# Readiness waits for the split activation halves in the shared projection routine of the tensor queue

A Trainium2 kernel in raw Bass, reviewed for correctness before it was run.

## The reference

~~~python
import math
import jax, jax.numpy as jnp
from jax import lax
import numpy as np
D_MODEL = 1024
BATCH = 1
SEQ = 256
DEPTH = 2
HEAD_DIM = 64
N_HEADS_DIFF = 4
N_HEADS_DIL = 6
N_HEADS_MOBA = 6
N_HEADS_MIX = N_HEADS_DIFF + N_HEADS_DIL + N_HEADS_MOBA
MIX_WIDTH = N_HEADS_MIX * HEAD_DIM
DIFF_HALF = HEAD_DIM // 2
ROPE_THETA = 500000.0
ROPE_FRACTION = 4
DILATED_PAIRS = ((128, 1), (512, 4), (2048, 16))
MOBA_BLOCK = 256
MOBA_TOPK = 3
MOBA_Q_CHUNK = 64
Q_BLOCK = 128
MEM_LEN = 256
N_HEADS_MEM = 4
MEM_WIDTH = N_HEADS_MEM * HEAD_DIM
D_FF = -(-(8 * D_MODEL) // (3 * 256)) * 256
EPS = 1e-6
kernel_name = "hymba_style_diff_dilated_moba_hybrid"
def rms_norm(x, w):
    xf = x.astype(jnp.float32)
    y = xf * lax.rsqrt(jnp.mean(xf * xf, axis=-1, keepdims=True) + EPS)
    return (y * w.astype(jnp.float32)).astype(x.dtype)
def rotary(x, positions, rot_dim):
    half = rot_dim // 2
    inv_freq = ROPE_THETA ** (-jnp.arange(half, dtype=jnp.float32) / half)
    ang = positions.astype(jnp.float32)[..., None] * inv_freq
    cos = jnp.cos(ang)[:, :, None, :]
    sin = jnp.sin(ang)[:, :, None, :]
    xr = x[..., :rot_dim].astype(jnp.float32)
    x1, x2 = xr[..., :half], xr[..., half:]
    rot = jnp.concatenate([x1 * cos - x2 * sin, x2 * cos + x1 * sin], axis=-1).astype(x.dtype)
    return jnp.concatenate([rot, x[..., rot_dim:]], axis=-1)
def diff_qk_prep(t, gain, positions):
    B, S, H, _ = t.shape
    t = t.reshape(B, S, 2 * H, DIFF_HALF)
    t = rotary(rms_norm(t, gain), positions, DIFF_HALF // ROPE_FRACTION)
    return t.reshape(B, S, H, 2, DIFF_HALF)
def diff_attention(q1, q2, k1, k2, v, lam):
    B, S, H, Dh = q1.shape
    scale = Dh ** -0.5
    key_idx = jnp.arange(S)
    def one_block(start):
        qs1 = lax.dynamic_slice_in_dim(q1, start, Q_BLOCK, axis=1)
        qs2 = lax.dynamic_slice_in_dim(q2, start, Q_BLOCK, axis=1)
        q_idx = start + jnp.arange(Q_BLOCK)
        mask = (key_idx[None, :] <= q_idx[:, None])[None, None]
        s1 = jnp.einsum('bqhd,bkhd->bhqk', qs1, k1, preferred_element_type=jnp.float32) * scale
        s2 = jnp.einsum('bqhd,bkhd->bhqk', qs2, k2, preferred_element_type=jnp.float32) * scale
        p1 = jax.nn.softmax(jnp.where(mask, s1, -jnp.inf), axis=-1)
        p2 = jax.nn.softmax(jnp.where(mask, s2, -jnp.inf), axis=-1)
        p = (p1 - lam * p2).astype(v.dtype)
        return jnp.einsum('bhqk,bkhd->bqhd', p, v)
    out = lax.map(one_block, jnp.arange(S // Q_BLOCK) * Q_BLOCK)
    return jnp.moveaxis(out, 0, 1).reshape(B, S, H, v.shape[-1])
def dilated_branch(q, k, v, window, dilation):
    B, S, H, D = q.shape
    W = window // dilation
    unit = dilation * W
    Sp = -(-S // unit) * unit
    nc = Sp // unit
    pad = Sp - S
    def to_blocks(t):
        t = jnp.pad(t, ((0, 0), (0, pad), (0, 0), (0, 0)))
        return t.reshape(B, nc, W, dilation, H, D)
    def with_prev(t):
        prev = jnp.pad(t, ((0, 0), (1, 0), (0, 0), (0, 0), (0, 0), (0, 0)))[:, :-1]
        return jnp.concatenate([prev, t], axis=2)
    qb = to_blocks(q)
    kw = with_prev(to_blocks(k))
    vw = with_prev(to_blocks(v))
    s = jnp.einsum('bcirhd,bcjrhd->bcrhij', qb, kw, preferred_element_type=jnp.float32) * (D ** -0.5)
    m_q = jnp.arange(nc)[:, None, None] * W + jnp.arange(W)[None, :, None]
    m_k = jnp.arange(nc)[:, None, None] * W + jnp.arange(2 * W)[None, None, :] - W
    delta = m_q - m_k
    valid = (delta >= 0) & (delta <= W) & (m_k >= 0)
    s = jnp.where(valid[None, :, None, None, :, :], s, -jnp.inf)
    lse = jax.nn.logsumexp(s, axis=-1)
    p = jnp.exp(s - lse[..., None]).astype(v.dtype)
    o = jnp.einsum('bcrhij,bcjrhd->bcirhd', p, vw).reshape(B, Sp, H, D)[:, :S]
    lse = jnp.transpose(lse, (0, 1, 4, 2, 3)).reshape(B, Sp, H)[:, :S]
    return o, lse
def dilated_mixture(q, k, v):
    outs, lses = [], []
    for window, dilation in DILATED_PAIRS:
        o, lse = dilated_branch(q, k, v, window, dilation)
        outs.append(o)
        lses.append(lse)
    w = jax.nn.softmax(jnp.stack(lses, axis=0), axis=0)
    o = jnp.sum(w[..., None] * jnp.stack(outs, axis=0).astype(jnp.float32), axis=0)
    return o.astype(v.dtype)
def moba_attention(q, k, v):
    B, S, H, D = q.shape
    scale = D ** -0.5
    Sp = -(-S // MOBA_BLOCK) * MOBA_BLOCK
    nblk = Sp // MOBA_BLOCK
    n_sel = min(MOBA_TOPK, nblk)
    pad = Sp - S
    kp = jnp.pad(k, ((0, 0), (0, pad), (0, 0), (0, 0)))
    vp = jnp.pad(v, ((0, 0), (0, pad), (0, 0), (0, 0)))
    kbt = kp.reshape(B, nblk, MOBA_BLOCK, H, D).transpose(0, 1, 3, 2, 4)
    vbt = vp.reshape(B, nblk, MOBA_BLOCK, H, D).transpose(0, 1, 3, 2, 4)
    k_mean = jnp.mean(kbt.astype(jnp.float32), axis=3)
    b_idx = jnp.arange(B)[:, None, None, None]
    h_idx = jnp.arange(H)[None, None, :, None]
    blk_ids = jnp.arange(nblk)
    def one_chunk(start):
        qs = lax.dynamic_slice_in_dim(q, start, MOBA_Q_CHUNK, axis=1)
        q_pos = start + jnp.arange(MOBA_Q_CHUNK)
        own = start // MOBA_BLOCK
        gate = jnp.einsum('bqhd,bnhd->bqhn', qs.astype(jnp.float32), k_mean)
        gate = jnp.where(blk_ids < own, gate, -jnp.inf)
        _, sel = lax.top_k(gate, n_sel)
        sel_valid = sel < own
        ks = kbt[b_idx, sel, h_idx]
        vs = vbt[b_idx, sel, h_idx]
        s_sel = jnp.einsum('bqhd,bqhnkd->bqhnk', qs, ks, preferred_element_type=jnp.float32) * scale
        s_sel = jnp.where(sel_valid[..., None], s_sel, -jnp.inf).reshape(B, MOBA_Q_CHUNK, H, n_sel * MOBA_BLOCK)
        k_own = lax.dynamic_slice_in_dim(kp, own * MOBA_BLOCK, MOBA_BLOCK, axis=1)
        v_own = lax.dynamic_slice_in_dim(vp, own * MOBA_BLOCK, MOBA_BLOCK, axis=1)
        own_pos = own * MOBA_BLOCK + jnp.arange(MOBA_BLOCK)
        s_own = jnp.einsum('bqhd,bkhd->bqhk', qs, k_own, preferred_element_type=jnp.float32) * scale
        s_own = jnp.where((own_pos[None, :] <= q_pos[:, None])[None, :, None, :], s_own, -jnp.inf)
        p = jax.nn.softmax(jnp.concatenate([s_sel, s_own], axis=-1), axis=-1).astype(v.dtype)
        p_sel = p[..., :n_sel * MOBA_BLOCK].reshape(B, MOBA_Q_CHUNK, H, n_sel, MOBA_BLOCK)
        p_own = p[..., n_sel * MOBA_BLOCK:]
        return (jnp.einsum('bqhnk,bqhnkd->bqhd', p_sel, vs)
                + jnp.einsum('bqhk,bkhd->bqhd', p_own, v_own))
    out = lax.map(one_chunk, jnp.arange(S // MOBA_Q_CHUNK) * MOBA_Q_CHUNK)
    return jnp.moveaxis(out, 0, 1).reshape(B, S, H, D)
def memory_cross_attention(h, mem_n, w_q, w_kv, w_o, q_gain, k_gain):
    B, S, _ = h.shape
    M = mem_n.shape[1]
    q = rms_norm((h @ w_q).reshape(B, S, N_HEADS_MEM, HEAD_DIM), q_gain)
    kv = (mem_n @ w_kv).reshape(B, M, 2, N_HEADS_MEM, HEAD_DIM)
    k = rms_norm(kv[:, :, 0], k_gain)
    v = kv[:, :, 1]
    s = jnp.einsum('bshd,bmhd->bhsm', q, k, preferred_element_type=jnp.float32) * (HEAD_DIM ** -0.5)
    p = jax.nn.softmax(s, axis=-1).astype(v.dtype)
    o = jnp.einsum('bhsm,bmhd->bshd', p, v).reshape(B, S, MEM_WIDTH)
    return o @ w_o
def swiglu(h, w_gate_up, w_down):
    gu = h @ w_gate_up
    g, u = gu[..., :D_FF], gu[..., D_FF:]
    return (jax.nn.silu(g) * u) @ w_down
def setup_inputs(seed: int = 0) -> dict:
    key = jax.random.key(seed)
    ks = iter(jax.random.split(key, 40))
    def nrm(shape, scale):
        return jax.random.normal(next(ks), shape, dtype=jnp.float32) * scale
    def gain(shape):
        return 1.0 + nrm(shape, 0.02)
    L = DEPTH
    return {
        "x": nrm((BATCH, SEQ, D_MODEL), 1.0),
        "mem": nrm((BATCH, MEM_LEN, D_MODEL), 1.0),
        "positions": jnp.broadcast_to(jnp.arange(SEQ, dtype=jnp.int32)[None, :], (BATCH, SEQ)),
        "norm_mix": gain((L, D_MODEL)),
        "w_in": nrm((L, D_MODEL, 3 * MIX_WIDTH), D_MODEL ** -0.5),
        "qn_diff": gain((L, DIFF_HALF)),
        "kn_diff": gain((L, DIFF_HALF)),
        "lambda_q1": nrm((L, DIFF_HALF), 0.1),
        "lambda_k1": nrm((L, DIFF_HALF), 0.1),
        "lambda_q2": nrm((L, DIFF_HALF), 0.1),
        "lambda_k2": nrm((L, DIFF_HALF), 0.1),
        "subln_diff": gain((L, HEAD_DIM)),
        "qn_dil": gain((L, HEAD_DIM)),
        "kn_dil": gain((L, HEAD_DIM)),
        "qn_moba": gain((L, HEAD_DIM)),
        "kn_moba": gain((L, HEAD_DIM)),
        "w_out": nrm((L, MIX_WIDTH, D_MODEL), MIX_WIDTH ** -0.5),
        "norm_cross": gain((L, D_MODEL)),
        "norm_mem": gain((L, D_MODEL)),
        "w_mq": nrm((L, D_MODEL, MEM_WIDTH), D_MODEL ** -0.5),
        "w_mkv": nrm((L, D_MODEL, 2 * MEM_WIDTH), D_MODEL ** -0.5),
        "qn_mem": gain((L, HEAD_DIM)),
        "kn_mem": gain((L, HEAD_DIM)),
        "w_mo": nrm((L, MEM_WIDTH, D_MODEL), MEM_WIDTH ** -0.5),
        "norm_ffn": gain((L, D_MODEL)),
        "w_gate_up": nrm((L, D_MODEL, 2 * D_FF), D_MODEL ** -0.5),
        "w_down": nrm((L, D_FF, D_MODEL), D_FF ** -0.5),
    }
def reference(x, mem, positions, norm_mix, w_in, qn_diff, kn_diff, lambda_q1, lambda_k1,
              lambda_q2, lambda_k2, subln_diff, qn_dil, kn_dil, qn_moba, kn_moba, w_out,
              norm_cross, norm_mem, w_mq, w_mkv, qn_mem, kn_mem, w_mo, norm_ffn,
              w_gate_up, w_down):
    B, S, _ = x.shape
    a_end = N_HEADS_DIFF
    b_end = N_HEADS_DIFF + N_HEADS_DIL
    rot = HEAD_DIM // ROPE_FRACTION
    for l in range(DEPTH):
        h = rms_norm(x, norm_mix[l])
        qkv = (h @ w_in[l]).reshape(B, S, 3, N_HEADS_MIX, HEAD_DIM)
        q, k, v = qkv[:, :, 0], qkv[:, :, 1], qkv[:, :, 2]
        lam_init = 0.8 - 0.6 * math.exp(-0.3 * l)
        lam = (jnp.exp(jnp.sum(lambda_q1[l].astype(jnp.float32) * lambda_k1[l].astype(jnp.float32)))
               - jnp.exp(jnp.sum(lambda_q2[l].astype(jnp.float32) * lambda_k2[l].astype(jnp.float32)))
               + lam_init)
        qa = diff_qk_prep(q[:, :, :a_end], qn_diff[l], positions)
        ka = diff_qk_prep(k[:, :, :a_end], kn_diff[l], positions)
        o_a = diff_attention(qa[:, :, :, 0], qa[:, :, :, 1], ka[:, :, :, 0], ka[:, :, :, 1],
                             v[:, :, :a_end], lam)
        o_a = rms_norm(o_a, subln_diff[l]) * (1.0 - lam_init)
        qb = rotary(rms_norm(q[:, :, a_end:b_end], qn_dil[l]), positions, rot)
        kb = rotary(rms_norm(k[:, :, a_end:b_end], kn_dil[l]), positions, rot)
        o_b = dilated_mixture(qb, kb, v[:, :, a_end:b_end])
        qc = rotary(rms_norm(q[:, :, b_end:], qn_moba[l]), positions, rot)
        kc = rotary(rms_norm(k[:, :, b_end:], kn_moba[l]), positions, rot)
        o_c = moba_attention(qc, kc, v[:, :, b_end:])
        mix = jnp.concatenate([o_a, o_b.astype(o_a.dtype), o_c.astype(o_a.dtype)], axis=2)
        x = x + mix.reshape(B, S, MIX_WIDTH) @ w_out[l]
        x = x + memory_cross_attention(rms_norm(x, norm_cross[l]), rms_norm(mem, norm_mem[l]),
                                       w_mq[l], w_mkv[l], w_mo[l], qn_mem[l], kn_mem[l])
        x = x + swiglu(rms_norm(x, norm_ffn[l]), w_gate_up[l], w_down[l])
    return x
_drawn_inputs = setup_inputs
def setup_inputs(seed=0):
    import zlib
    import numpy as np
    out = dict(_drawn_inputs(seed))
    spreads = {}
    factors = {'norm_mix': 2.747,
     'qn_diff': 6.413,
     'kn_diff': 6.077,
     'lambda_q1': 8.0,
     'subln_diff': 4.376,
     'qn_dil': 8.0,
     'kn_dil': 8.0,
     'qn_moba': 8.0,
     'kn_moba': 8.0,
     'norm_cross': 8.0,
     'norm_mem': 8.0,
     'qn_mem': 8.0,
     'kn_mem': 8.0,
     'norm_ffn': 2.97}
    for name, (base, spread) in spreads.items():
        noise = np.random.default_rng([zlib.crc32(name.encode()), seed]).standard_normal(out[name].shape)
        drawn = base * np.exp(spread * noise) if base else spread * noise
        out[name] = __import__('jax').numpy.asarray(drawn.astype(out[name].dtype))
    for name, factor in factors.items():
        out[name] = (out[name] * factor).astype(out[name].dtype)
    return out
~~~

## The kernel before

This version failed with a data race:

~~~text
RaceCondition: Single-core race (core 0)
READ(thi) without proper synchronization with prior op WRITE(thi) which is Activation instruction #98, but this READ is only synchronized with Activation instructions through #96.
Prior Instruction I-579 : ACT Activation wait:S[t_ps]>=6 out=[dt.float32r@thi_set+1024:[[2048, 128], [1, 1024]]] in=[dt.float32@ps_set+1024:[[4096, 128], [1, 1024]], 0, 1, 0] func=ActivationFunctionType.Copy  update:S[t_hi]++1
Current Instruction I-3049 :  PE Matmult wait:S[lo_done1]>=6 out=[dt.float32@ps_set+3072:[[4096, 128], [1, 512]]] in=[dt.float32r@whi1_set:[[2048, 128], [1, 512]], dt.float32r@thi_set+1024:[[2048, 128], [1, 128]]] start_tensor_calc=False stop_tensor_calc=False tile_size=(128, 128) tile_position=(0, 0) 
~~~

Parts that the change does not touch are left out, as marked.

~~~python
import math
from contextlib import ExitStack
import numpy as np
import concourse.bass as bass
from concourse import mybir
P = 128
F32 = mybir.dt.float32
F32R = mybir.dt.float32r
I32 = mybir.dt.int32
ALU = mybir.AluOpType
ACT = mybir.ActivationFunctionType
AX_X = mybir.AxisListType.X
D = 1024
SEQ = 256
DEPTH = 2
HD = 64
HEADS = 16
DIFF, DIL, MOBA = 4, 6, 6
MEM_HEADS = 4
MEM_W = MEM_HEADS * HD
FF = 2816
EPS = 1e-6
THETA = 500000.0
T = SEQ // P
KC = D // P
HALF = KC // 2
NCHUNK = 3 * D // 512
FCH = FF // P
PAIRS = FCH // 2
RING = 3
U_QKV, U_MKV, U_OUT, U_MQ, U_MO, U_FFN = 0, 12, 14, 18, 20, 21
UNITS = U_FFN + 3 * PAIRS
FILLS = UNITS // RING
assert UNITS % RING == 0 and U_FFN % RING == 0
B_MIX, B_MEM, B_HEADS, B_CROSS, B_FFN = range(5)
BUILDS = 5
SOFTMAXES = [(h, (h % 2) * HD + a * 32, 32) for h in range(DIFF) for a in range(2)]
SOFTMAXES += [(h, (h % 2) * HD, HD) for h in range(DIFF, HEADS)]
NS = len(SOFTMAXES)
LAST_OF = [max(n for n in range(NS) if SOFTMAXES[n][0] == h) for h in range(HEADS)]
NEG = -1.0e30
GROUPS = 2 * DIFF + DIL + MOBA
ROT = ((2 * DIFF, 32, 4, 0, 0), (DIL + MOBA, 64, 8, DIFF * HD, 4))
NFREQ = 12
# ... lines 45 to 49 left out
def trunk(nc, x, mem, positions, w, gains, consts, out):
    with ExitStack() as ctx:
        def sb(name, shape, dt=F32):
            return ctx.enter_context(nc.sbuf_tensor(name, shape, dt))
        def signal(name, per_layer=1):
            return Signal(ctx.enter_context(nc.semaphore(name)), per_layer)
# ... lines 56 to 60 left out
        thi = sb("thi", [P, KC, SEQ], F32R)
        tlo = sb("tlo", [P, KC, SEQ], F32R)
        qkv = sb("qkv", [P, T, 3 * D])
        qT = sb("qT", [P, KC, SEQ])
# ... lines 65 to 113 left out
        ps = ctx.enter_context(nc.psum_tensor("ps", [P, 8, 512], F32))
# ... lines 115 to 143 left out
        t_ps = signal("t_ps", 2 * BUILDS)
        t_hi = signal("t_hi", 2 * BUILDS)
        t_lo = signal("t_lo", 2 * BUILDS)
        proj_out = signal("proj_out", NCHUNK)
        mkv_out = signal("mkv_out", 1)
# ... lines 149 to 198 left out
        def _(sp):
# ... lines 200 to 202 left out
            def load(layer, u, src, pair=0):
                s = u % RING
                if layer or u >= RING:
                    sp.wait_ge(hi_done[s].sem, hi_done[s].at(layer, fill(u, pair)))
                    sp.wait_ge(lo_done[s].sem, lo_done[s].at(layer, fill(u, pair)))
                for dst, part in src:
                    sp.dma_start(dst, part).then_inc(raw_in[s].sem, 16)
            def view(u, k):
                return raw[u % RING][:].rearrange("p (k n) -> p k n", k=k)
# ... lines 212 to 246 left out
        def _(pool):
# ... lines 248 to 261 left out
            for layer in range(DEPTH):
# ... lines 263 to 268 left out
                pool.wait_ge(s_gain.sem, s_gain.at(layer, 16 * 5))
                pool.wait_ge(t_ps.sem, t_ps.at(layer, 2 * B_MIX + 2))
                if layer + 1 < DEPTH:
                    pool.dma_start(g_mix[:], gains["norm_mix"][layer + 1:layer + 2, :].to_broadcast((P, D)))\
# ... lines 273 to 277 left out
                for t in range(T):
                    ins = pool.tensor_scalar(xn[:, t, :], xn[:, t, :], mem_r[:, t:t + 1], None, ALU.mult)
                link(ins)
                pool.tensor_tensor(xn[:], xn[:], g_mem[:].unsqueeze(1).to_broadcast((P, T, D)), ALU.mult)\
                    .then_inc(xm_ready.sem, 1)
                for part in range(2):
                    y = qkv[:, :, part * D:(part + 1) * D]
                    pool.wait_ge(scaled.sem, scaled.at(layer, part + 1))
                    if layer == 0 and part == 0:
                        pool.wait_ge(s_sin.sem, 1)
                    link(pool.tensor_tensor(y, y, g_qk[part][:].unsqueeze(1).to_broadcast((P, T, D)), ALU.mult))
                    for n, (groups, width, half, col, tab) in enumerate(ROT):
                        v = y[:, :, col:col + groups * width].rearrange("p t (g w) -> p t g w", w=width)
# ... lines 291 to 307 left out
        def _(act):
# ... lines 309 to 318 left out
            def build_hi(layer, b, h, bank):
                act.wait_ge(t_ps.sem, t_ps.at(layer, 2 * b + h + 1))
                act.activation(half_of(thi, h), banks(bank, bank + 2), ACT.Copy).then_inc(t_hi.sem, 1)
            def squares_of_x(layer, n):
                if layer == 0 and n == 0:
                    for h in range(2):
                        act.wait_ge(s_x[h].sem, 16)
# ... lines 326 to 333 left out
            for layer in range(DEPTH):
                for h in range(2):
                    build_hi(layer, B_MIX, h, 2 * h)
                if layer:
                    act.wait_ge(x_new.sem, x_new.at(layer, 0))
# ... lines 339 to 347 left out
                for c in range(NCHUNK):
# ... lines 349 to 358 left out
                    if c in (1, 3):
                        part = c // 2
                        act.wait_ge(proj_out.sem, proj_out.at(layer, c + 1))
                        if part:
                            act.wait_ge(scaled.sem, scaled.at(layer, part))
                        act.activation(sq[:], qkv[:, :, part * D:(part + 1) * D], ACT.Square)\
                            .then_inc(sqr.sem, 1)
                    split_hi(layer, 2 * c + 4)
                    if layer == 0 and c == 0:
                        act.wait_ge(s_cs.sem, 1)
                        act.activation(cs[:], ang[:], ACT.Sin).then_inc(s_sin.sem, 1)
# ... lines 370 to 402 left out
                split_hi(layer, 16)
                build_hi(layer, B_HEADS, 0, 0)
                split_hi(layer, 17)
                build_hi(layer, B_HEADS, 1, 2)
                split_hi(layer, 18)
                split_hi(layer, 19)
                split_hi(layer, 20)
                for h in range(2):
                    build_hi(layer, B_CROSS, h, 2 * h)
                squares_of_x(layer, 1)
                act.wait_ge(kmT_ps.sem, kmT_ps.at(layer, 1))
# ... lines 414 to 460 left out
        def _(dve):
# ... lines 462 to 471 left out
            def rsqrt(n):
                v, h, y, t = (a[:, 0:n] for a in (nv, nh, ny, nt))
                dve.tensor_scalar(h, v, -0.5, None, ALU.mult)
                link(dve.tensor_scalar(y.bitcast(I32), v.bitcast(I32), -0.5, 1597463007.0, ALU.mult, ALU.add))
                for _ in range(3):
# ... lines 477 to 486 left out
            def gain_x(gain, h):
                cols = slice(512 * h, 512 * h + 512)
                dve.tensor_tensor(xn[:, :, cols], xs[:, :, cols], gain[:, cols].unsqueeze(1).to_broadcast((P, T, 512)),
                                  ALU.mult).then_inc(xn_ready.sem, 1)
            def build_lo(layer, b, h, bank):
                dve.wait_ge(t_hi.sem, t_hi.at(layer, 2 * b + h + 1))
                dve.tensor_tensor(half_of(tlo, h), banks(bank, bank + 2), half_of(thi, h).bitcast(F32), ALU.subtract)\
                   .then_inc(t_lo.sem, 1)
            def by_head(a, heads):
                return a.rearrange("p t (h d) -> p t h d", h=heads)
# ... lines 497 to 504 left out
            def every_head(gain, heads):
                return gain.unsqueeze(1).unsqueeze(1).to_broadcast((P, T, heads, HD))
            def add_to_x(layer, units, first_bank, gain, scale=None):
                for c in range(2):
                    cols = slice(512 * c, 512 * c + 512)
                    dve.wait_ge(used[units[c][0] % RING].sem, used_after(layer, *units[c]))
                    b = first_bank[c]
                    if scale is None:
                        ins = dve.tensor_tensor(xs[:, :, cols], ps[:, b:b + 2, :], xs[:, :, cols], ALU.add)
                    else:
                        for t in range(T):
                            ins = dve.scalar_tensor_tensor(xs[:, t, cols], ps[:, b + t, :], scale[:, t:t + 1],
                                                           xs[:, t, cols], ALU.mult, ALU.add)
                    if c == 0:
                        if gain is not None:
                            link(ins)
                            gain_x(gain, 0)
                    else:
                        ins.then_inc(x_new.sem, 1)
                        x_news[0] += 1
                        if gain is not None:
                            dve.wait_ge(x_new.sem, x_news[0])
                            gain_x(gain, 1)
# ... lines 528 to 535 left out
            def tables():
# ... lines 537 to 540 left out
                for t in range(T):
                    for i in range(2):
                        ins = dve.tensor_scalar(ang[:, i, t, :], freqs, pos_f[:, t:t + 1], None, ALU.mult)
                link(ins)
                magic = 12582912.0
                for i, quarter in ((0, 0.25), (1, 0.0)):
                    ins = dve.tensor_scalar(turns[:, i], ang[:, i], 1.0 / (2.0 * math.pi), quarter, ALU.mult, ALU.add)
                link(ins)
                link(dve.tensor_scalar(turns[:], turns[:], magic, None, ALU.add))
                link(dve.tensor_scalar(turns[:], turns[:], -magic, None, ALU.add))
                for c in TWO_PI:
                    link(dve.scalar_tensor_tensor(ang[:].rearrange("p i t f -> p (i t f)"),
                                                  turns[:].rearrange("p i t f -> p (i t f)"), -c,
                                                  ang[:].rearrange("p i t f -> p (i t f)"), ALU.mult, ALU.add))
                link(dve.tensor_scalar(ang[:, 0], ang[:, 0], math.pi / 2, None, ALU.add))
                dve.tensor_scalar(ang[:], ang[:], 3.1415925, -3.1415925, ALU.min, ALU.max).then_inc(s_cs.sem, 1)
                for i in range(2):
# ... lines 558 to 560 left out
                for l in range(DEPTH):
                    ins = dve.tensor_scalar(g_sub[:, l, :], g_sub[:, l, :], 1.0 - lam_init(l), None, ALU.mult)
                    dve.tensor_tensor(g_km[:, l, :], g_km[:, l, :], g_qm[:, l, :], ALU.mult)
                ins = dve.memset(nt[:, 0:32], 0.0)
# ... lines 565 to 567 left out
                for l in range(DEPTH):
                    ins = dve.tensor_scalar(neg_lam[:, l:l + 1], neg_lam[:, l:l + 1], -lam_init(l), None, ALU.add)
                link(ins)
            for layer in range(DEPTH):
                for h in range(2):
                    build_lo(layer, B_MIX, h, 2 * h)
                roots_of_x(layer, 0)
                split_lo(layer, 2)
                if layer == 0:
# ... lines 577 to 579 left out
                    dve.tensor_copy(mem_r[:], ny[:, 0:T]).then_inc(s_memr.sem, 1)
                def scale_qk(part):
                    y = qkv[:, :, part * D:(part + 1) * D]
                    dve.wait_ge(sqr.sem, sqr.at(layer, part + 1))
                    link(dve.tensor_reduce(g32[:], sq[:].rearrange("p (t g w) -> p t g w", t=T, w=32), AX_X, ALU.add))
                    v = nv[:, 0:T * GROUPS].rearrange("p (t g) -> p t g", t=T)
# ... lines 586 to 596 left out
                for c in range(NCHUNK):
# ... lines 598 to 602 left out
                    if c < 5:
                        split_lo(layer, 2 * c + 4)
                    if layer == 0 and c == 0:
                        tables()
                    if c == 4:
# ... lines 608 to 611 left out
                def mask_max(n):
# ... lines 613 to 621 left out
                    dve.wait_ge(masked.sem, masked.at(layer, n + 1))
                    dve.tensor_scalar(nm[:, n, :], mx[:, n, :], -float(rows) ** -0.5, None, ALU.mult)\
                       .then_inc(nmax.sem, 1)
                def combine(h):
# ... lines 626 to 651 left out
                for n in range(NS + 3):
                    if n < NS:
                        mask_max(n)
                    for h in range(HEADS):
                        if h < DIFF and LAST_OF[h] + 1 == n:
                            combine(h)
                        if h % 2 and LAST_OF[h] + 2 == n:
                            probT_out(h)
                    if n in MEM_BUILD_AT:
# ... lines 661 to 670 left out
                heads_out(1).then_inc(xn_ready.sem, 1)
                build_lo(layer, B_HEADS, 0, 0)
                build_lo(layer, B_HEADS, 1, 2)
                dve.wait_ge(mkv_out.sem, mkv_out.at(layer, 1))
                y = by_head(kvm[:, :, 0:MEM_W], MEM_HEADS)
# ... lines 676 to 682 left out
                for h in range(2):
                    build_lo(layer, B_CROSS, h, 2 * h)
                roots_of_x(layer, 1)
                split_lo(layer, 20)
# ... lines 687 to 691 left out
                link(dve.tensor_reduce(nh[:, 0:8], squares, AX_X, ALU.add))
                link(dve.tensor_scalar(nt[:, 0:8], nh[:, 0:8], 1.0 / HD, None, ALU.mult))
                for t in range(T):
                    ins = dve.tensor_scalar(nv[:, 4 * t:4 * t + 4], nt[:, 4 * t:4 * t + 4], nm[:, NS - 1, t:t + 1],
# ... lines 696 to 723 left out
                dve.wait_ge(om_hi.sem, om_hi.at(layer, 1))
                dve.tensor_tensor(tlo[:, 0:2, :].rearrange("p k n -> p (k n)"), ps[:, 7, :],
                                  thi[:, 0:2, :].rearrange("p k n -> p (k n)").bitcast(F32), ALU.subtract)\
                   .then_inc(om_lo.sem, 1)
# ... lines 728 to 734 left out
                for t in range(T):
                    ins = dve.tensor_scalar(rs_diag[:, t * P:(t + 1) * P], ident, rs[:, 2, t:t + 1], None, ALU.mult)
                ins.then_inc(diag_ready.sem, 1)
                dve.wait_ge(row_ps.sem, row_ps.at(layer, 1))
                dve.tensor_copy(rs_row, ps[:, 2, 0:SEQ]).then_inc(row_out.sem, 1)
                dve.wait_ge(row_out.sem, row_out.at(layer, 1))
                def gate_step(pair, b):
                    dve.wait_ge(used[(U_FFN + b) % RING].sem, used_after(layer, U_FFN + b, pair))
                    if not_first(pair):
                        dve.wait_ge(silu_done.sem, silu_done.at(layer, pair * 2 + b - 1))
                    dve.tensor_tensor(gate_n[b], ps[:, b, 0:256], rs_row, ALU.mult).then_inc(gate_done.sem, 1)
                def glu_step(pair, b):
                    f = pair * 2 + b
                    dve.wait_ge(silu_done.sem, silu_done.at(layer, f + 1))
                    dve.tensor_tensor(act_f[b], ps[:, b, 256:512], silu_g[b], ALU.mult).then_inc(glu.sem, 1)
                    dve.wait_ge(glu.sem, glu.at(layer, f + 1))
                    if not_first(pair):
                        if b == 0:
                            dve.wait_ge(down_even.sem, down_even.at(layer, pair))
                        else:
                            dve.wait_ge(used[(U_FFN + 2) % RING].sem, used_after(layer, U_FFN + 2, pair - 1))
                    dve.tensor_copy(ahi[b][:], act_f[b]).then_inc(act_hi.sem, 1)
                    dve.wait_ge(act_hi.sem, act_hi.at(layer, f + 1))
                    dve.tensor_tensor(alo[b][:], act_f[b], ahi[b][:].bitcast(F32), ALU.subtract)\
                       .then_inc(act_lo.sem, 1)
                gate_step(0, 0)
                glu_step(0, 0)
                split_lo(layer, U_FFN, 1)
                split_lo(layer, U_FFN + 2, 0)
                gate_step(0, 1)
                glu_step(0, 1)
                split_lo(layer, U_FFN + 1, 1)
                with dve.Fori(1, PAIRS - 1) as i:
                    gate_step(i, 0)
                    glu_step(i, 0)
                    split_lo(layer, U_FFN, i + 1)
                    split_lo(layer, U_FFN + 2, i)
                    gate_step(i, 1)
                    glu_step(i, 1)
                    split_lo(layer, U_FFN + 1, i + 1)
                gate_step(PAIRS - 1, 0)
                glu_step(PAIRS - 1, 0)
                if layer + 1 < DEPTH:
                    split_lo(layer + 1, 0)
                split_lo(layer, U_FFN + 2, PAIRS - 1)
                gate_step(PAIRS - 1, 1)
                glu_step(PAIRS - 1, 1)
                if layer + 1 < DEPTH:
                    split_lo(layer + 1, 1)
                    dve.wait_ge(s_gmix.sem, s_gmix.at(layer, 16))
                add_to_x(layer, [(U_FFN + 2, PAIRS - 1)] * 2, (4, 6), g_mix if layer + 1 < DEPTH else None, rs[:, 2, :])
        @block.tensor
        def _(pe):
            def build(layer, b, h, bank, src):
                for k in range(4 * h, 4 * h + 4):
                    for t in range(T):
                        a = (k - 4 * h) * SEQ + t * P
                        ins = pe.transpose(ps[:, bank + a // 512, a % 512:a % 512 + P],
                                           src[:, t, k * P:(k + 1) * P], ident)
                ins.then_inc(t_ps.sem, 1)
            def build_of_x(layer, b):
                for h in range(2):
                    pe.wait_ge(xn_ready.sem, xn_ready.at(layer, XN_OF[b] + h + 1))
                    build(layer, b, h, 2 * h, xn)
            def with_unit(layer, u, chunks, cols, acc, k0, first, last, lo_of=None):
                s = u % RING
                pe.wait_ge(lo_done[s].sem, lo_done[s].at(layer, fill(u) + 1))
                n = min(cols, 512)
                for part in (thi, tlo):
                    if part is tlo and lo_of is not None:
                        pe.wait_ge(t_lo.sem, t_lo.at(layer, lo_of))
                    for k in range(chunks):
                        for t in range(T):
                            for c in range(cols // n):
                                a = k * cols + c * n
                                x_t = part[:, k0 + k, t * P:(t + 1) * P]
                                end = last and k == chunks - 1
                                if part is thi:
                                    pe.matmul(acc(t, c), x_t, whi[s][:, a:a + n], start=first and k == 0, stop=False)
                                    pe.matmul(acc(t, c), x_t, wlo[s][:, a:a + n], start=False, stop=False)
                                else:
                                    ins = pe.matmul(acc(t, c), x_t, whi[s][:, a:a + n], start=False, stop=end)
                ins.then_inc(used[s].sem, 1)
            pe.wait_ge(s_table.sem, 16)
            for layer in range(DEPTH):
                build_of_x(layer, B_MIX)
                def transpose_qk(part, half, bank):
                    for j in range(4 * half, 4 * half + 4):
                        for t in range(T):
                            a = (j % 4) * SEQ + t * P
                            ins = pe.transpose(ps[:, bank + a // 512, a % 512:a % 512 + P],
                                               qkv[:, t, part * D + j * P:part * D + (j + 1) * P], ident)
                    ins.then_inc(qkT_ps.sem, 1)
                for c in range(NCHUNK):
                    if c >= 2:
                        pe.wait_ge(proj_out.sem, proj_out.at(layer, c - 1))
                    if c == 5:
                        pe.wait_ge(roped.sem, roped.at(layer, 1))
                        for half in range(2):
                            transpose_qk(0, half, 2 * half)
                    def acc(t, _):
                        return ps[:, 4 + 2 * (c % 2) + t, :]
                    for h in range(2):
                        if c == 0:
                            pe.wait_ge(t_hi.sem, t_hi.at(layer, 2 * B_MIX + h + 1))
                        with_unit(layer, U_QKV + 2 * c + h, 4, 512, acc, 4 * h, h == 0, h == 1,
                                  2 * B_MIX + h + 1 if c == 0 else None)
                pe.wait_ge(roped.sem, roped.at(layer, 2))
                pe.wait_ge(qkT_act.sem, qkT_act.at(layer, 1))
                pe.wait_ge(qkT_dve.sem, qkT_dve.at(layer, 1))
                for half in range(2):
                    transpose_qk(1, half, 2 * half)
                def score(n):
                    h, base, rows = SOFTMAXES[n]
                    if n >= 2:
                        pe.wait_ge(masked.sem, masked.at(layer, n - 1))
                    j = h // 2
                    q, k = qT[base:base + rows, j, :], kT[base:base + rows, j, :]
                    pe.matmul(ps[:, n % 2, 0:P], q[:, 0:P], k[:, 0:P], start=True, stop=True)
                    pe.matmul(ps[:, n % 2, P:3 * P], q[:, P:2 * P], k, start=True, stop=True)\
                      .then_inc(scores.sem, 1)
                def transpose_p(m):
                    n = 2 * m if m < DIFF else m + DIFF
                    if m < DIFF:
                        pe.wait_ge(combined.sem, combined.at(layer, m + 1))
                    else:
                        pe.wait_ge(probs.sem, probs.at(layer, n + 1))
                    if m >= 2:
                        if m % 2:
                            pe.wait_ge(pT_dve.sem, pT_dve.at(layer, m // 2))
                        else:
                            pe.wait_ge(pT_act.sem, pT_act.at(layer, m // 2))
                    for b in range(3):
                        ins = pe.transpose(ps[:, 2 + m % 2, b * P:(b + 1) * P], prob[n % 4][:, b * P:(b + 1) * P], ident)
                    ins.then_inc(pT_ps.sem, 1)
                def weigh_v(m):
                    if m % 2:
                        pe.wait_ge(pT_dve.sem, pT_dve.at(layer, m // 2 + 1))
                    else:
                        pe.wait_ge(pT_act.sem, pT_act.at(layer, m // 2 + 1))
                    if m == 8:
                        pe.wait_ge(o_read.sem, o_read.at(layer, 1))
                    p = probT[m % 3]
                    a = (m % 8) * HD
                    v = qkv[:, :, 2 * D + m * HD:2 * D + (m + 1) * HD]
                    pe.matmul(ps[:, 4, a:a + HD], p[:, 0:P], v[:, 0, :], start=True, stop=True)
                    pe.matmul(ps[:, 5, a:a + HD], p[:, P:2 * P], v[:, 0, :], start=True, stop=False)
                    pe.matmul(ps[:, 5, a:a + HD], p[:, 2 * P:3 * P], v[:, 1, :], start=False, stop=True)\
                      .then_inc(pv.sem, 1)
                def mem_piece(i):
                    k, t = i // 2, i % 2
                    u = U_MKV + k // 4
                    s = u % RING
                    if i % 8 == 0:
                        pe.wait_ge(lo_done[s].sem, lo_done[s].at(layer, fill(u) + 1))
                    if i == 0:
                        pe.wait_ge(t_lo.sem, t_lo.at(layer, 2 * B_MEM + 2))
                    cols = slice((k % 4) * 512, (k % 4) * 512 + 512)
                    tok = slice(t * P, (t + 1) * P)
                    acc = ps[:, 6 + t, :]
                    pe.matmul(acc, thi[:, k, tok], whi[s][:, cols], start=(k == 0), stop=False)
                    pe.matmul(acc, thi[:, k, tok], wlo[s][:, cols], start=False, stop=False)
                    ins = pe.matmul(acc, tlo[:, k, tok], whi[s][:, cols], start=False, stop=(k == KC - 1))
                    if i % 8 == 7:
                        ins.then_inc(used[s].sem, 1)
                pe.wait_ge(qkT_act.sem, qkT_act.at(layer, 2))
                pe.wait_ge(qkT_dve.sem, qkT_dve.at(layer, 2))
                for n in range(NS + 5):
                    if n < NS:
                        score(n)
                    if n in MEM_TRANSPOSE_AT:
                        h = MEM_TRANSPOSE_AT.index(n)
                        if h == 0:
                            pe.wait_ge(xm_ready.sem, xm_ready.at(layer, 1))
                            pe.wait_ge(proj_out.sem, proj_out.at(layer, NCHUNK))
                        else:
                            pe.wait_ge(t_lo.sem, t_lo.at(layer, 2 * B_MEM + 1))
                        build(layer, B_MEM, h, 6, xn)
                    if MEM_PIECES_FROM <= n < MEM_PIECES_FROM + 16:
                        mem_piece(n - MEM_PIECES_FROM)
                    for m in range(HEADS):
                        if LAST_OF[m] + 2 == n:
                            transpose_p(m)
                        if LAST_OF[m] + (3 if m < 8 else 4) == n:
                            weigh_v(m)
                def out_acc(c):
                    return lambda t, _: ps[:, (6, 4)[c] + t, :]
                pe.wait_ge(xn_ready.sem, xn_ready.at(layer, 3))
                pe.wait_ge(masked.sem, masked.at(layer, NS))
                build(layer, B_HEADS, 0, 0, xn)
                pe.wait_ge(t_hi.sem, t_hi.at(layer, 2 * B_HEADS + 1))
                pe.wait_ge(mkv_out.sem, mkv_out.at(layer, 1))
                with_unit(layer, U_OUT, 4, 512, out_acc(0), 0, True, False, 2 * B_HEADS + 1)
                pe.wait_ge(xn_ready.sem, xn_ready.at(layer, 4))
                pe.wait_ge(pT_dve.sem, pT_dve.at(layer, HEADS // 2))
                build(layer, B_HEADS, 1, 2, xn)
                with_unit(layer, U_OUT + 1, 4, 512, out_acc(1), 0, True, False)
                with_unit(layer, U_OUT + 2, 4, 512, out_acc(0), 4, False, True, 2 * B_HEADS + 2)
                with_unit(layer, U_OUT + 3, 4, 512, out_acc(1), 4, False, True)
                def transpose_small(src, bank, sig):
                    for j in range(2):
                        for t in range(T):
                            a = j * SEQ + t * P
                            ins = pe.transpose(ps[:, bank, a:a + P], src[:, t, j * P:(j + 1) * P], ident)
                    ins.then_inc(sig.sem, 1)
                build_of_x(layer, B_CROSS)
                pe.wait_ge(km_ready.sem, km_ready.at(layer, 1))
                transpose_small(kvm, 6, kmT_ps)
                for h in range(2):
                    pe.wait_ge(t_hi.sem, t_hi.at(layer, 2 * B_CROSS + h + 1))
                    with_unit(layer, U_MQ + h, 4, MEM_W, lambda t, _: ps[:, 4 + t, 0:MEM_W], 4 * h, h == 0, h == 1,
                              2 * B_CROSS + h + 1)
                pe.wait_ge(mq_out.sem, mq_out.at(layer, 1))
                transpose_small(qm, 7, qmT_ps)
                pe.wait_ge(kmT_out.sem, kmT_out.at(layer, 1))
                pe.wait_ge(qmT_out.sem, qmT_out.at(layer, 1))
                def mem_transpose_p(g):
                    pe.wait_ge(m_probs.sem, m_probs.at(layer, g + 1))
                    if g >= 2:
                        pe.wait_ge(m_pT.sem, m_pT.at(layer, g - 1))
                    for t in range(T):
                        for k in range(T):
                            a = k * SEQ + t * P
                            ins = pe.transpose(ps[:, 5 + g % 2, a:a + P],
                                               prob[g][:, 256 * t + k * P:256 * t + (k + 1) * P], ident)
                    ins.then_inc(m_pT_ps.sem, 1)
                def mem_weigh_v(g):
                    pe.wait_ge(m_pT.sem, m_pT.at(layer, g + 1))
                    for t in range(T):
                        for k in range(T):
                            ins = pe.matmul(ps[:, 4, t * 256 + g * HD:t * 256 + (g + 1) * HD],
                                            probT[g % 3][:, k * SEQ + t * P:k * SEQ + (t + 1) * P],
                                            kvm[:, k, MEM_W + g * HD:MEM_W + (g + 1) * HD],
                                            start=(k == 0), stop=(k == T - 1))
                    ins.then_inc(m_pv.sem, 1)
                for g in range(MEM_HEADS):
                    base, j = (g % 2) * HD, g // 2
                    for t in range(T):
                        ins = pe.matmul(ps[:, g, 256 * t:256 * t + 256], qmT[base:base + HD, j, t * P:(t + 1) * P],
                                        kmT[base:base + HD, j, :], start=True, stop=True)
                    ins.then_inc(m_scores.sem, 1)
                for g in range(MEM_HEADS + 1):
                    if g < MEM_HEADS:
                        mem_transpose_p(g)
                    if g >= 1:
                        mem_weigh_v(g - 1)
                pe.wait_ge(om_ready.sem, om_ready.at(layer, 1))
                transpose_small(om, 7, omT_ps)
                pe.wait_ge(om_lo.sem, om_lo.at(layer, 1))
                with_unit(layer, U_MO, 2, D, lambda t, c: ps[:, 2 * c + t, :], 0, True, True)
                build_of_x(layer, B_FFN)
                def gate_up(pair, b, lo_of=None):
                    s = (U_FFN + b) % RING
                    pe.wait_ge(lo_done[s].sem, lo_done[s].at(layer, fill(U_FFN + b, pair) + 1))
                    if not_first(pair):
                        pe.wait_ge(glu.sem, glu.at(layer, pair * 2 + b - 1))
                    for j in range(2):
                        acc = ps[:, b, 256 * j:256 * j + 256]
                        for k in range(KC):
                            a = (2 * k + j) * P
                            pe.matmul(acc, whi[s][:, a:a + P], thi[:, k, :], start=(k == 0), stop=False)
                            pe.matmul(acc, whi[s][:, a:a + P], tlo[:, k, :], start=False, stop=False)
                            ins = pe.matmul(acc, wlo[s][:, a:a + P], thi[:, k, :], start=False, stop=(k == KC - 1))
                    ins.then_inc(used[s].sem, 1)
                def down(pair, b, first=False, last=False):
                    s = (U_FFN + 2) % RING
                    if b == 0:
                        pe.wait_ge(lo_done[s].sem, lo_done[s].at(layer, fill(U_FFN + 2, pair) + 1))
                    pe.wait_ge(act_lo.sem, act_lo.at(layer, pair * 2 + b + 1))
                    for c in range(2):
                        for t in range(T):
                            a = b * D + c * 512
                            acc = ps[:, 4 + 2 * c + t, :]
                            tok = slice(t * P, (t + 1) * P)
                            pe.matmul(acc, ahi[b][:, tok], whi[s][:, a:a + 512], start=first, stop=False)
                            pe.matmul(acc, ahi[b][:, tok], wlo[s][:, a:a + 512], start=False, stop=False)
                            ins = pe.matmul(acc, alo[b][:, tok], whi[s][:, a:a + 512], start=False, stop=last)
                    ins.then_inc((down_even.sem, used[s].sem)[b], 1)
                pe.wait_ge(t_lo.sem, t_lo.at(layer, 2 * B_FFN + 2))
                gate_up(0, 0)
                if layer == 0:
# ... lines 1016 to 1018 left out
                gate_up(0, 1)
                down(0, 0, first=True)
                with pe.Fori(1, PAIRS) as i:
                    gate_up(i, 0)
                    down(i - 1, 1)
                    gate_up(i, 1)
                    down(i, 0)
                down(PAIRS - 1, 1, last=True)
MEM_TRANSPOSE_AT = (1, 3)
MEM_BUILD_AT = (2, 4)
MEM_PIECES_FROM = 6
HALF_AT = LAST_OF[7] + 4
XN_OF = {B_MIX: 0, B_HEADS: 2, B_CROSS: 4, B_FFN: 6}
N_SMALL = 3 * HD + 4 * 32
N_TABLE = 7 * P + NFREQ
def not_first(pair):
    return not isinstance(pair, int) or pair > 0
def lam_init(layer):
    return 0.8 - 0.6 * math.exp(-0.3 * layer)
# ... lines 1038 to 1044 left out
TWO_PI = split_two_pi()
def mask_table():
    q = np.arange(SEQ)[:, None]
    k = np.arange(SEQ)[None, :]
    d = q - k
    count = [(d >= 0).astype(np.float64),
# ... lines 1051 to 1057 left out
def freq_table():
    parts = [THETA ** (-np.arange(half, dtype=np.float32) / np.float32(half)) for half in (4, 8)]
    return np.concatenate(parts).astype(np.float32)[None, :]
def const_table():
    return np.concatenate([np.eye(P, dtype=np.float32), mask_table().reshape(P, -1),
                           np.tile(freq_table(), (P, 1))], axis=1)
WEIGHTS = ("w_in", "w_out", "w_mq", "w_mkv", "w_mo", "w_gate_up", "w_down")
GAINS = ("norm_mix", "norm_cross", "norm_mem", "norm_ffn")
SMALL = ("subln_diff", "qn_mem", "kn_mem", "lambda_q1", "lambda_k1", "lambda_q2", "lambda_k2")
def kernel(**inputs):
# ... lines 1068 to 1071 left out
    def put(name, a):
        a = np.ascontiguousarray(a)
        arrays[f"in_{name}"] = a
        return nc.dram_tensor(f"in_{name}", a.shape, mybir.dt.from_np(a.dtype), kind="ExternalInput").ap()
    def tiled(kind):
        parts = [np.tile(np.asarray(inputs[f"{kind}_{n}"]), (1, reps))
# ... lines 1078 to 1088 left out
    out = nc.dram_tensor("out", (1, SEQ, D), F32, kind="ExternalOutput").ap()
# ... lines 1090 to 1093 left out
~~~

## The change

The projections multiply a transposed activation held as two float32r parts, `thi` and `tlo`, by weights split the same way. The `thi` products may start while the vector engine is still forming `tlo`. The change moves the wait for `thi` into `with_unit`, so one argument, `built`, names the half-build that both parts must have reached. Every call that is first to use a freshly built half then waits on `t_hi` before its `thi` products and on `t_lo` before its `tlo` products, and the separate `t_hi` waits at the call sites go away.

~~~diff
--- before.py
+++ after.py
@@ -795,15 +795,17 @@
             def build_of_x(layer, b):
                 for h in range(2):
                     pe.wait_ge(xn_ready.sem, xn_ready.at(layer, XN_OF[b] + h + 1))
                     build(layer, b, h, 2 * h, xn)
-            def with_unit(layer, u, chunks, cols, acc, k0, first, last, lo_of=None):
+            def with_unit(layer, u, chunks, cols, acc, k0, first, last, built=None):
                 s = u % RING
                 pe.wait_ge(lo_done[s].sem, lo_done[s].at(layer, fill(u) + 1))
                 n = min(cols, 512)
+                if built is not None:
+                    pe.wait_ge(t_hi.sem, t_hi.at(layer, built))
                 for part in (thi, tlo):
-                    if part is tlo and lo_of is not None:
-                        pe.wait_ge(t_lo.sem, t_lo.at(layer, lo_of))
+                    if part is tlo and built is not None:
+                        pe.wait_ge(t_lo.sem, t_lo.at(layer, built))
                     for k in range(chunks):
                         for t in range(T):
                             for c in range(cols // n):
                                 a = k * cols + c * n
@@ -834,10 +836,8 @@
                             transpose_qk(0, half, 2 * half)
                     def acc(t, _):
                         return ps[:, 4 + 2 * (c % 2) + t, :]
                     for h in range(2):
-                        if c == 0:
-                            pe.wait_ge(t_hi.sem, t_hi.at(layer, 2 * B_MIX + h + 1))
                         with_unit(layer, U_QKV + 2 * c + h, 4, 512, acc, 4 * h, h == 0, h == 1,
                                   2 * B_MIX + h + 1 if c == 0 else None)
                 pe.wait_ge(roped.sem, roped.at(layer, 2))
                 pe.wait_ge(qkT_act.sem, qkT_act.at(layer, 1))
@@ -921,9 +921,8 @@
                     return lambda t, _: ps[:, (6, 4)[c] + t, :]
                 pe.wait_ge(xn_ready.sem, xn_ready.at(layer, 3))
                 pe.wait_ge(masked.sem, masked.at(layer, NS))
                 build(layer, B_HEADS, 0, 0, xn)
-                pe.wait_ge(t_hi.sem, t_hi.at(layer, 2 * B_HEADS + 1))
                 pe.wait_ge(mkv_out.sem, mkv_out.at(layer, 1))
                 with_unit(layer, U_OUT, 4, 512, out_acc(0), 0, True, False, 2 * B_HEADS + 1)
                 pe.wait_ge(xn_ready.sem, xn_ready.at(layer, 4))
                 pe.wait_ge(pT_dve.sem, pT_dve.at(layer, HEADS // 2))
@@ -940,9 +939,8 @@
                 build_of_x(layer, B_CROSS)
                 pe.wait_ge(km_ready.sem, km_ready.at(layer, 1))
                 transpose_small(kvm, 6, kmT_ps)
                 for h in range(2):
-                    pe.wait_ge(t_hi.sem, t_hi.at(layer, 2 * B_CROSS + h + 1))
                     with_unit(layer, U_MQ + h, 4, MEM_W, lambda t, _: ps[:, 4 + t, 0:MEM_W], 4 * h, h == 0, h == 1,
                               2 * B_CROSS + h + 1)
                 pe.wait_ge(mq_out.sem, mq_out.at(layer, 1))
                 transpose_small(qm, 7, qmT_ps)
~~~

## The check

The check is the build for the chip, then a run in the instruction-level simulator with its race detector on. The run must end, and the outputs must be finite and agree with the reference within bounds. The ways it can end:

A. it passes
B. a data race: two accesses to the same memory (SBUF, PSUM or DRAM) that nothing orders, a PSUM bank conflict among them
C. a semaphore race: a wait that different increments can meet, or an increment or clear that is not ordered with a wait and can change what the wait sees
D. deadlock or hang: instructions wait on each other for ever, whether the build finds the cycle, the simulator stops, or the run times out
E. NaN or inf turns up in an output or on the way
F. wrong values: finite, but they differ from the reference by more than the check allows
G. a read of memory that was never written or still holds another tile's data, or an access out of bounds
H. the build refuses the kernel: no space, an operand or instruction that the hardware rules do not allow, or a check of the builder such as low-precision accumulation
I. the chip stops the program with an error

## The review, before the run

**The reported pair.** The read is at `thi_set+1024`, which is k = 4 at 256 columns each. It uses `whi1`, waits on `lo_done1>=6` and writes at `ps_set+3072`, bank 6. Unit 16 (`U_OUT + 2`) has 16 % 3 = 1 and `fill` 5, so this is `with_unit(layer, U_OUT + 2, 4, 512, out_acc(0), 4, False, True, 2 * B_HEADS + 2)`. The writer waits on `t_ps>=6`, so it is `build_hi(layer, B_HEADS, 1, 2)`. Before the change the tensor queue had waited on `t_hi` only to 5 at that point, and its wait for `t_lo` 6 came after the `thi` products. Now `pe.wait_ge(t_hi.sem, t_hi.at(layer, built))` waits for 6 before the first product. This closes the pair.

**Other first readers of a half of `thi`.**
- QKV, c = 0: `built` is 1 for h = 0 and 2 for h = 1, the same numbers as the removed waits. For c ≥ 1 it is None, but the queue has already passed both.
- `U_OUT`: `built` is 5, as in the removed line. `U_OUT + 1` reads k 0..3, covered by 5. `U_OUT + 3` reads k 4..7 after the wait for 6.
- `U_MQ + h`: `built` is 7 and 8, as before.
- `mem_piece`: waits for `t_lo` 4. `build_lo` waits on `t_hi` before it increments `t_lo`, so this also orders `thi`. The earlier run passed these reads before it stopped.
- `U_MO`: `om_lo` follows `om_hi` on the vector queue.
- `gate_up`: `t_lo` 10 comes before the first call.

**Counts.** Five builds of two halves give 10 increments per layer, which matches `signal("t_hi", 2 * BUILDS)`. Only `build_hi` is shown incrementing `t_hi`, always on the scalar queue in the order MIX, MEM, HEADS, CROSS, FFN. No wait in the visible code can be met by a foreign increment.

**Deadlock.** Each new or moved wait names the same index as a `t_lo` wait in the same call, and `t_lo` n cannot come before `t_hi` n. The call's only increment, `used`, is at its end, so no other engine could see progress from the call before that point anyway. The added wait cannot close a new cycle.
- One chain by numbers: `split_hi(17)` reuses `whi[2]` and needs `U_OUT` finished. `U_OUT` needs `t_hi` 5 and `t_lo` 5, and the scalar queue issues `build_hi(layer, B_HEADS, 0, 0)` before `split_hi(17)`.
- `build_hi` for half 1 then needs `t_ps` 6, which the tensor queue sends before `U_OUT + 1`.

**Overwriting `thi` and `tlo`.** `build_hi` waits on `t_ps` from transposes that stand later in the tensor queue than every earlier reader. The Trainium skill's TensorE page says matmuls complete in program order, so the increment covers those reads. `build_lo` follows through `t_hi`.

**PSUM banks.** While the vector engine reads banks 0–3 in `build_lo`, the early `thi` products go to 4–5 (QKV c = 0, `U_OUT + 1`, `U_MQ`) or 6–7 (`U_OUT`, `U_OUT + 2`). The skill's PSUM page makes a collision a matter of bank and quadrant, and the banks are disjoint here. The CROSS build reuses 0–3 only after `t_lo` 5 and 6 have been awaited. Memory scores reuse 0–3 after `t_lo` 7 and 8.

**Accumulation.** `start` stays on the first `thi` product of the first half, and `stop` on the last `tlo` product. `U_OUT + 2` continues banks 6–7 with start False, and nothing writes those banks in between. The arithmetic and its order are unchanged.

**Shapes and build.** `built` replaces `lo_of` at the same position, so the positional calls still fit. The remaining `lo_of` in `gate_up` is its own unused parameter.

**Least trust.** The earlier run stopped in layer 0 at `U_OUT + 2`. Cross attention, the `Fori` FFN loops and the wrap into layer 1 have no shown result for this version, and parts of the scalar and vector queues are left out. The visible waits there (`act_lo`, `down_even`, `glu`, `om_lo`, the `xn_ready` offsets 0/2/4/6) are consistent.

Chances: A 0.81, B 0.09, C 0.01, D 0.03, E 0.01, F 0.03, G 0.01, H 0.01, I 0.00.

Forecast: A.

## The result

The version passed the check.

## Why

**The race that stopped the earlier run.** The reported read starts at `thi_set+1024`, which is k = 4 at 256 columns each. It uses `whi1` and writes bank 6, since 3072 / 512 = 6. That fits unit 16, `U_OUT + 2`, called with `k0` = 4. The writer waits on `t_ps>=6`, so it is `build_hi(layer, B_HEADS, 1, 2)`.

The other three places where a new half is first read through `with_unit` (QKV, `U_OUT`, `U_MQ`) had their own `t_hi` wait. `U_OUT + 2` had only a `t_lo` wait, placed after the `thi` products. The tensor queue had therefore waited on `t_hi` only to 5. Now `pe.wait_ge(t_hi.sem, t_hi.at(layer, built))` stands before `for part in (thi, tlo):`, and `built` is `2 * B_HEADS + 2` = 6. The earlier failure and this pass settle that pair.

**The removed waits.** QKV now waits for 1 and 2, `U_OUT` for 5, and `U_MQ` for 7 and 8, the same numbers as before. Of the calls with `built` None, QKV from c = 1, `U_OUT + 1` and `U_OUT + 3` read halves already awaited (1 and 2, 5, and 6), and `U_MO` stands behind its own wait for `om_lo`. `mem_piece` and the first `gate_up` call stand behind a wait for `t_lo` and none for `t_hi` of their build. That is enough, because `build_lo` waits on `t_hi` n before it increments `t_lo` n.

**No new wait cycle.** Each call with `built` already waited for `t_lo` of the same number, which cannot come before `t_hi`. Nothing between the two waits increments a semaphore, since `ins.then_inc(used[s].sem, 1)` comes at the end.

**Overwriting.** `build_hi` waits on `t_ps`. Those transposes stand behind every earlier reader of `thi` in the tensor queue.

**Banks.** At the changed calls `build_hi` and `build_lo` read banks 0–3 while the products write 4–7. The MEM build goes to banks 6–7, and `mem_piece` writes those only after `t_lo` 4. The CROSS build reuses 0–3 only after `t_lo` 5 and 6 have been awaited.

**Numbers.** No `start`, `stop` or product order changes.

**Slips that would have broken it (not run).**
- `2 * B_HEADS + 1` at `U_OUT + 2` would wait for 5, already met, and bring the same race back.
- The new wait moved under `if part is tlo` would leave the `thi` products of every first reader through `with_unit` with no `t_hi` wait for their half in front of them.
- `2 * B_HEADS + 2` at `U_OUT` would deadlock. In tensor code order the wait in `U_OUT` stands first and `build(layer, B_HEADS, 1, 2, xn)` later. The wait needs `build_hi` of half 1, and that needs `t_ps` 6 from the later transposes.

**What is not settled.** The earlier run reports one race and shows nothing beyond it. The pass covers the later code as a whole, but the waits in the left-out lines cannot be checked here one by one. No timing is shown, so what starting the `thi` products early gains is open.

## On a chip

A simulator pass does not show that the values stay inside the bounds on a chip. The Trainium skill's ScalarE page says the activation functions are evaluated there from piecewise cubics with per-function error budgets, and nothing shown says how closely the simulator follows them. How the `float32r` products round on the chip is likewise supported by nothing shown.

## The review in hindsight

The forecast was right. The deciding step tied the reported addresses to `U_OUT + 2` and saw that this call's `t_hi` wait is now for 6, before the first `thi` product. It then listed the other first readers of `thi` with the wait that covers each. The argument against a deadlock was also sound: the added wait names an index that the same call awaits anyway, and nothing is released in between.

One overstatement remains. The review gives the `build_hi` order as "MIX, MEM, HEADS, CROSS, FFN" and says that `split_hi(17)` "needs `U_OUT` finished". The MEM and FFN builds of the scalar queue and the body of `split_hi` are in left-out lines, so these are inferences from `signal("t_hi", 2 * BUILDS)`, the waits on the vector and tensor queues, and the ring of three.

## What to carry to other kernels

When a routine reads two buffers that become ready at different times, check that a wait for each stands before its first read. A wait for the later buffer, placed after the earlier buffer's reads, protects nothing before it. List all call sites that are the first to read a new build and write the awaited number beside each: here three of the four places that go through `with_unit` had the wait and the fourth raced. When a wait moves earlier on a queue, check that nothing between its new and old place releases what the awaited engine needs.
